# A change to a kernel

A Trainium2 kernel in Tile. Each change is traced through the code before it is run; then its result is given, and at the end why.

## The inputs

From the reference program:

~~~python
D_MODEL = 1024
BATCH = 1
SEQ = 512
DEPTH = 1
HEAD_DIM = 64
ROPE_THETA = 10000.0
NORM_EPS = 1e-6
NEG_INF = -1e30
DIFF_HEADS = 4
DIFF_V_DIM = 2 * HEAD_DIM
DIFF_WIDTH = DIFF_HEADS * DIFF_V_DIM
Q_BLOCK = 128
NSA_HEADS = 8
NSA_KV_GROUPS = 2
NSA_HEADS_PER_GROUP = NSA_HEADS // NSA_KV_GROUPS
NSA_WIDTH = NSA_HEADS * HEAD_DIM
KV_COLS = NSA_KV_GROUPS * HEAD_DIM
CMP_BLOCK = 32
CMP_STRIDE = 16
CMP_HIDDEN = 4 * HEAD_DIM
SLC_BLOCK = 64
SLC_TOPK = 16
WINDOW = 512
NSA_Q_BLOCK = 64
N_BRANCHES = 3
MIX_WIDTH = DIFF_WIDTH + NSA_WIDTH
IN_COLS = 2 * DIFF_HEADS * 2 * HEAD_DIM + DIFF_WIDTH + NSA_WIDTH + 6 * KV_COLS + NSA_HEADS * N_BRANCHES
D_FF = ((8 * D_MODEL + 3 * 256 - 1) // (3 * 256)) * 256
kernel_name = 'hybrid_diffattn_nsa_block'
_drawn_inputs = setup_inputs
def setup_inputs(seed: int = 0) -> dict:
    key = jax.random.key(seed)
    k = jax.random.split(key, 24)
    L = DEPTH
    def nrm(kk, shape, scale):
        return jax.random.normal(kk, shape, jnp.float32) * scale
    def gain(kk, n):
        return 1.0 + 0.05 * jax.random.normal(kk, (L, n), jnp.float32)
    cmp_in = CMP_BLOCK * HEAD_DIM
    return {
        'x': nrm(k[0], (BATCH, SEQ, D_MODEL), 1.0),
        'attn_pre_norm': gain(k[1], D_MODEL),
        'w_in': nrm(k[2], (L, D_MODEL, IN_COLS), D_MODEL ** -0.5),
        'lambda_q1': nrm(k[3], (L, HEAD_DIM), 0.1),
        'lambda_k1': nrm(k[4], (L, HEAD_DIM), 0.1),
        'lambda_q2': nrm(k[5], (L, HEAD_DIM), 0.1),
        'lambda_k2': nrm(k[6], (L, HEAD_DIM), 0.1),
        'diff_subln': gain(k[7], DIFF_V_DIM),
        'k_cmp_pos': nrm(k[8], (L, CMP_BLOCK, HEAD_DIM), 0.1),
        'k_cmp_w1': nrm(k[9], (L, cmp_in, CMP_HIDDEN), cmp_in ** -0.5),
        'k_cmp_w2': nrm(k[10], (L, CMP_HIDDEN, HEAD_DIM), CMP_HIDDEN ** -0.5),
        'v_cmp_pos': nrm(k[11], (L, CMP_BLOCK, HEAD_DIM), 0.1),
        'v_cmp_w1': nrm(k[12], (L, cmp_in, CMP_HIDDEN), cmp_in ** -0.5),
        'v_cmp_w2': nrm(k[13], (L, CMP_HIDDEN, HEAD_DIM), CMP_HIDDEN ** -0.5),
        'w_out': nrm(k[14], (L, MIX_WIDTH, D_MODEL), MIX_WIDTH ** -0.5),
        'attn_post_norm': gain(k[15], D_MODEL),
        'ffn_pre_norm': gain(k[16], D_MODEL),
        'w_gate': nrm(k[17], (L, D_MODEL, D_FF), D_MODEL ** -0.5),
        'w_up': nrm(k[18], (L, D_MODEL, D_FF), D_MODEL ** -0.5),
        'w_down': nrm(k[19], (L, D_FF, D_MODEL), D_FF ** -0.5),
        'ffn_post_norm': gain(k[20], D_MODEL),
    }
def setup_inputs(seed=0):
    import zlib
    import numpy as np
    out = dict(_drawn_inputs(seed))
    spreads = {}
    factors = {'lambda_q2': 200.0, 'k_cmp_pos': 22.89, 'lambda_q1': 3.63}
    for name, (base, spread) in spreads.items():
        noise = np.random.default_rng([zlib.crc32(name.encode()), seed]).standard_normal(out[name].shape)
        drawn = base * np.exp(spread * noise) if base else spread * noise
        out[name] = jnp.asarray(drawn.astype(out[name].dtype))
    for name, factor in factors.items():
        out[name] = (out[name] * factor).astype(out[name].dtype)
    return out
~~~

## The kernel

This version passes the check below. Parts that the changes do not touch are left out, as marked.

~~~python
from contextlib import ExitStack
import numpy as np
import concourse.bass as bass
import concourse.tile as tile
from concourse import mybir
from concourse._compat import with_exitstack
F32 = mybir.dt.float32
F32R = mybir.dt.float32r
BF16 = mybir.dt.bfloat16
AF = mybir.ActivationFunctionType
OP = mybir.AluOpType
AX = mybir.AxisListType
PSUM = bass.MemoryType.PSUM
P = 128
D_MODEL = 1024
SEQ = 512
NT = SEQ // P
NK = D_MODEL // P
HEAD_DIM = 64
HALF = HEAD_DIM // 2
ROPE_THETA = 10000.0
EPS = 1e-6
NEG_INF = -1e30
BIG = 3.0e38
DIFF_HEADS = 4
NSA_HEADS = 8
GROUPS = 2
HPG = NSA_HEADS // GROUPS
CMP_BLOCK = 32
CMP_STRIDE = 16
NCMP = (SEQ - CMP_BLOCK) // CMP_STRIDE + 1
NPAD = 32
CMP_HIDDEN = 4 * HEAD_DIM
NLH = CMP_BLOCK // 2
D_FF = ((8 * D_MODEL + 3 * 256 - 1) // (3 * 256)) * 256
NF = D_FF // P
LAM_INIT = 0.8 - 0.6 * float(np.exp(0.0))
NVG = 4 * HEAD_DIM + 3 * NSA_HEADS
DQ0, DK0, KCVC, DQ1, DK1, NQ0, KSKW, NQ1 = range(8)
SCALE = HEAD_DIM ** -0.5
WARM = 20
WARMX = 3
FIRST_PAIR = {"C": KCVC, "q0": DQ0, "k0": DK0, "n0": NQ0, "s": KSKW, "q1": DQ1, "k1": DK1, "n1": NQ1}
ORDER = (
    "C v1 q1 q0 k1 cv n1 W0 k0 n0 ck s v0 g W4 D0 D1 W1 N0 N1 N2 N3 W5 N4 W2 W3 N5 D2 M0 N6 W6 W7 M1 M2 M3 D3 F0 F1 N7"
)
HP = 400
POOL_LO = "157"
PSB = {"mm": 2, "sc": 3, "tr": 2, "av": 1}
MIX_A = (0, 1, 4, 5)
MIX_B = (2, 3, 6, 7)
NSC = "appp"
DSC = "pdpp"
RSB = "av"
CMPT = "mm"
BUFS = {"q": 2, "k": 4, "pt": 2, "c": 2, "o": 3}
LAST = 3
RAHEAD = 3
HOFF, HSLOTS = 8, 3
PRE, PAIRS = 4, 7
AHEAD, PRELEAD = 3, (2, 4, 5, 6, 7, 8, 9, 10, 11)
YPOS, YN = 3, 1
PB = 4
USE_W = "4"
HP2 = 1
NS = 36
WB = (3, 3, 3)
NB = {"big": 8, "ru": 2, "t21": 2}
HP3 = 60
PREE = "adad"
TRH = ("tr", "gu", "tr", "tr")
HIF = ()
HIT = ()
HIQ = ()
OTH = "a"
OTL = "p"
HIS = "d"
# ... lines 78 to 83 left out
):
    nc = tc.nc
    act, dve, pool, pe = nc.scalar, nc.vector, nc.gpsimd, nc.tensor
    def f32(ap):
        return ap.bitcast(F32)
    cpool = ctx.enter_context(tc.tile_pool(name="const", bufs=1))
    wpool = ctx.enter_context(tc.tile_pool(name="weights", bufs=3))
    dram = ctx.enter_context(tc.tile_pool(name="scratch", bufs=1, space=bass.MemoryType.DRAM))
    def load_w(src, w=1024):
        raw = wpool.tile([P, 1024], F32, tag="raw", name="wraw", bufs=WB[0])
        nc.sync.dma_start(raw[:, :w], src)
        return raw
    def to_r(eng, dst, src):
        if eng == "a":
            act.activation(dst, src, AF.Copy)
        else:
            dve.tensor_copy(dst, src)
    def split_slots():
        return [wpool.tile([P, 1024], F32R, tag=t, name="w" + t, bufs=b) for t, b in (("hi", WB[1]), ("lo", WB[2]))]
    def split_w(raw, w=1024, lo_eng=None, hi_eng="a"):
        hi, lo = split_slots()
        to_r(hi_eng, hi[:, :w], raw[:, :w])
        (lo_eng or dve).tensor_tensor(lo[:, :w], raw[:, :w], f32(hi[:, :w]), OP.subtract)
        return hi, lo
    eps = cpool.tile([P, 1], F32, name="eps")
    dve.memset(eps, EPS)
    last_exp = [None]
    def rsqrt_mean(outp, ss, scale, tag="h"):
        n = ss.shape[-1]
        v, y, t = (cpool.tile([P, n], F32, tag=f"rr{j}{tag}", name="rr", bufs=2) for j in range(3))
        act.activation(y, ss, AF.Ln, bias=eps, scale=scale)
        last_exp[0] = act.activation(y, y, AF.Exp, scale=-0.5)
        dve.tensor_scalar(v, ss, scale, EPS, OP.mult, OP.add)
        if n == 1:
            dve.scalar_tensor_tensor(t, y, y, v, OP.mult, OP.mult)
# ... lines 119 to 123 left out
    S = ctx.enter_context(tc.tile_pool(name="s", bufs=NS, side="left"))
    pad = ctx.enter_context(tc.tile_pool(name="pad", bufs=1, side="left"))
    pad.tile([P, 8], F32, name="pad")
    R = ctx.enter_context(tc.tile_pool(name="r", bufs=2, side="left"))
    tctx = ExitStack()
    T = tctx.enter_context(tc.tile_pool(name="t", bufs=2, side="right"))
    ident = cpool.tile([P, P], F32, name="ident")
    ident_r = T.tile([P, P], F32R, bufs=1, name="ident_r")
    ident_b = T.tile([P, P], BF16, bufs=1, name="ident_b")
    mask_b = T.tile([P, SEQ], BF16, bufs=1, name="mask_b")
    cmask_b = T.tile([P, NT * NPAD], BF16, bufs=1, name="cmask_b")
    sel = T.tile([P, 2 * NPAD], F32, bufs=1, name="sel")
    valid = T.tile([P, 1], F32, bufs=1, name="valid")
    ones = cpool.tile([P, 1], F32, name="ones")
    gc = cpool.tile([P, NK + 1], F32, name="gc")
    rstd = T.tile([P, NT], F32, bufs=1, name="rstd")
    nrstd = T.tile([P, NT], F32, bufs=1, name="nrstd")
    lam = T.tile([P, 1], F32, bufs=1, name="lam")
    gates = T.tile([P, NT, 3 * NSA_HEADS], F32, bufs=1, name="gates")
    kch = T.tile([P, GROUPS, NPAD], F32R, bufs=1, name="kch")
    kcl = T.tile([P, GROUPS, NPAD], F32R, bufs=1, name="kcl")
    vcs = T.tile([P, GROUPS, HEAD_DIM], F32R, bufs=1, name="vcs")
    psctx = ExitStack()
    PS = psctx.enter_context(tc.tile_pool(name="ps", bufs=2, space=PSUM))
    def sslot(name, dt=F32R):
        return S.tile([P, SEQ], dt, tag="s", name=name)
    TAGS = {"o": BUFS["o"], "c": BUFS["c"], "op": 1}
    def tslot(name, dt=F32, tag="c"):
        return T.tile([P, SEQ], dt, tag=tag, name=name, bufs=TAGS[tag])
    def ps(tag, name, dt=F32):
        return PS.tile([P, SEQ], dt, tag=tag, name=name, bufs=PSB[tag])
    act.preload_act_table_set("natural_log_exp_and_others")
    nc.sync.dma_start(gc, gcol)
    xh, xl = [], []
    raws = {}
    sqs = [None, None]
    def warm(n):
        for j in range(n):
            pe.matmul(warm_ps, warm_b[:, :P], warm_b, start=True, stop=True)
# ... lines 163 to 166 left out
    def rope_tile():
        return R.tile([P, 4, SEQ], F32R, tag="rope", name="rope")
    xraws = [None] * (NK // 2)
    def load_x(k):
        if k % 2 == 0:
            xraws[k // 2] = T.tile([P, 2, SEQ], F32R, tag="k", name="xraw", bufs=BUFS["k"])
        t = f32(xraws[k // 2][:, k % 2])
        nc.sync.dma_start(t, xT[:, k])
        h = sslot(f"xh{k}")
        act.activation(h, t, AF.Copy, scale=gc[:, k:k + 1])
        xh.append(h)
        if 0 < k < 4:
            for _ in range(WARMX):
                pe.matmul(warm_ps, h[:, :P], h, start=True, stop=True)
    def low_x(k):
        t = f32(xraws[k // 2][:, k % 2])
        l = sslot(f"xl{k}")
        dve.scalar_tensor_tensor(l, t, gc[:, k:k + 1], f32(xh[k]), OP.mult, OP.subtract)
        xl.append(l)
    def load_fm(m, split=False):
        raws[m] = load_w(wf[m])
        if split:
            raws[m] = split_w(raws[m])
# ... lines 190 to 206 left out
    cst = tslot("cst", tag="o")
    nc.sync.dma_start(cst, consts)
    dve.tensor_copy(ident, cst[:, 0:P])
    dve.tensor_copy(ident_r, cst[:, 0:P])
# ... lines 211 to 220 left out
    zero = T.tile([P, GROUPS], F32, bufs=1, name="zero")
# ... lines 222 to 224 left out
    for j in range(4):
        nc.sync.dma_start(rp[j], rope[:, j])
    ssum = ps("tr", "ssum")
    for i in range(NT):
        for j in range(2):
            pe.matmul(ssum[:, i:i + 1], sqs[j][:, i * P:(i + 1) * P], ones, start=(j == 0), stop=(j == 1))
    ssum = ssum[:, :NT]
    rsqrt_mean(rstd, ssum, 1.0 / D_MODEL)
    dve.tensor_scalar_mul(nrstd, rstd, -1.0)
    rb = ps("tr", "rb")
# ... lines 235 to 239 left out
    lv = sslot("lv", F32)
    nc.sync.dma_start(lv[:, :4 * HEAD_DIM], lamv.partition_broadcast(P))
    l2 = T.tile([P, 2], F32, bufs=1, name="l2")
    for j in range(2):
# ... lines 244 to 249 left out
    def fm_tile(m):
        hi, lo = raws.pop(m)
        pt = ps("mm", f"fm{m}")
        seq = [(hi, xh), (lo, xh), (hi, xl)]
        n = 0
        for w, xx in seq:
            for k in range(NK):
                pe.matmul(pt, w[:, k * P:(k + 1) * P], xx[k], start=(n == 0), stop=(n == 3 * NK - 1))
                n += 1
        return pt
    def rope_pair(pair, scale, c=None, s=None):
        c = cos if c is None else c
        s = sin if s is None else s
        wide = rope_tile()
        t2, t1, b, a = (f32(wide[:, j]) for j in range(4))
        for half, outs in enumerate((((t1, c), (a, s)), ((t2, s), (b, c)))):
            m = 2 * pair + half
            if m not in raws:
                load_fm(m, True)
            pt = fm_tile(m)
# ... lines 270 to 276 left out
    def qk_pair(pair, scale):
# ... lines 278 to 280 left out
        d = dram.tile([4, HALF, 4, SEQ], F32, name=f"qk{pair}")
# ... lines 282 to 286 left out
        dve.tensor_tensor(lo2, a, f32(hi2), OP.subtract)
        nc.sync.dma_start(d.rearrange("m d c t -> (m d) c t"), f32(wide))
        return d
    def load_q(d, m):
        q = T.tile([P, SEQ], F32R, tag="q", name="qst", bufs=BUFS["q"])
        nc.sync.dma_start(f32(q), d[m].rearrange("d c t -> (d c) t"))
        return q
    def load_k(d, m):
        kk = T.tile([P, 2, SEQ], F32R, tag="k", name="kst", bufs=BUFS["k"])
        src = d[m].rearrange("d (c h) t -> (d c) (h t)", h=2)
        dst = f32(kk).rearrange("(x r) h t -> r x (h t)", r=2)
        for r in range(2):
            nc.sync.dma_start(dst[r], src)
        return kk
    def cmp_pair():
        _, a, b, t1, t2 = rope_pair(KCVC, 1.0, ckv, skv)
        de = f32(rope_tile())[:, :2].rearrange("p x (y n) -> p x y n", y=2)
        dve.tensor_tensor(de[:, :, 0].rearrange("p r n -> p n r"), t1.rearrange("p (n r) -> p n r", r=2),
                          t2.rearrange("p (n r) -> p n r", r=2), OP.subtract)
        dve.tensor_tensor(de[:, :, 1].rearrange("p r n -> p n r"), a.rearrange("p (n r) -> p n r", r=2),
                          b.rearrange("p (n r) -> p n r", r=2), OP.add)
        d = dram.tile([2, GROUPS, HALF, 2, 2, SEQ // 2], F32, name="kcvc")
        nc.sync.dma_start(d.rearrange("v g d r c n -> (v g d) r c n"), de)
        return d
    def hie(tok):
        return "d" if tok in HIT else "a"
    def dv_half(c2):
        ws, res = [], []
        for c in range(2):
            raw = load_w(wdv[c2][:, 1024 * c:1024 * (c + 1)])
            ws.append(split_w(raw, hi_eng=hie(f"v{c2}")))
        for i in range(NT):
            pt = ps("mm", f"dv{i}")[:, :256]
# ... lines 320 to 331 left out
    def vg_proj():
# ... lines 333 to 354 left out
        g0 = gates[:, 0].rearrange("p (h b) -> p h b", b=3)[:, :, 0]
        dve.tensor_scalar(g0, g0, valid, None, OP.mult)
        return res
    def compress(d, v, w1, w2, posd, w2cols):
        xx = tslot("cx", tag="c")
        nc.sync.dma_start(xx.rearrange("p (g n) -> p g n", g=GROUPS), d[v].rearrange("g d r c n -> (d r c) g n"))
        pos = T.tile([P, NLH], F32, tag="pos", name="pos", bufs=2)
        nc.sync.dma_start(pos, posd.rearrange("(a d) l -> d a l", d=HALF))
        w2t = T.tile([P, 2, w2cols], F32, name=f"w2_{v}", bufs=1)
        if v:
            nc.sync.dma_start(w2t, w2)
        else:
            w2r = tslot("w2r", tag="c")[:, :2 * P].rearrange("p (j n) -> p j n", j=2)
            nc.sync.dma_start(w2r, w2)
            for j in range(2):
                act.activation(w2t[:, j].rearrange("p (d c r) -> p d c r", c=2, r=2),
# ... lines 371 to 374 left out
        for half in range(2):
            st = T.tile([P, 2, SEQ], F32R, tag="k", name="cst", bufs=BUFS["k"])
# ... lines 377 to 415 left out
        else:
# ... lines 417 to 419 left out
            for j in range(2):
                for g in range(GROUPS):
                    src = (slice(None), j, slice(g * NPAD, g * NPAD + NCMP))
                    bc = [P, 4, NCMP]
                    dve.tensor_tensor(hv[:, j, g, :, :NCMP], ptv[src].unsqueeze(1).to_broadcast(bc),
# ... lines 425 to 435 left out
    BASE = [0, 4, 7, 9]
    def softmax_map(q, kk, l):
        ptiles = []
        for grp in ((0, 1), (2,), (3,)):
            st = ps("sc", "sc")
            off = 0
            for i in grp:
# ... lines 443 to 448 left out
                nm = T.tile([P, 1], F32, tag="nm", name="nm", bufs=8)
                pt = T.tile([P, w], F32, tag=f"p{i}", name="p", bufs=PB)
# ... lines 451 to 454 left out
    def transpose_p(pts, pth, ptl):
        for js in ((0,), (1,), (2, 3)):
            tr = ps("tr", "tr")
            n = 0
            for j in js:
                for i in range(j, NT):
                    pe.transpose(tr[:, n * P:(n + 1) * P], pts[i][:, j * P:(j + 1) * P], ident)
                    n += 1
            sl = slice(BASE[js[0]], BASE[js[0]] + n)
            trv = tr[:, :n * P].rearrange("p (j q) -> p j q", q=P)
            act.activation(pth[:, sl], trv, AF.Copy)
            dve.tensor_tensor(ptl[:, sl], trv, f32(pth[:, sl]), OP.subtract)
    def row_mul(eng, p, l):
        if eng == "p":
            pool.tensor_tensor(p, p, l.to_broadcast(list(p.shape)), OP.mult)
        elif eng == "a":
            act.activation(p, p, AF.Copy, scale=l)
        else:
            dve.tensor_scalar(p, p, l, None, OP.mult)
    def new_pt():
        return [T.tile([P, 10, P], F32R, tag="pt" + n, name="pt" + n, bufs=BUFS["pt"]) for n in "hl"]
    def blocks(t, j):
        return t[:, BASE[j]:BASE[j] + NT - j].rearrange("p i q -> p (i q)")
    oth, otl = {}, {}
    def diff_head(*a):
        with tc.high_priority(offset=HP):
            diff_head_(*a)
    def nsa_head(*a):
        with tc.high_priority(offset=HP):
            nsa_head_(*a)
    def diff_head_(h, qd, kd, dv):
        l = T.tile([P, 2, NT], F32, tag="l", name="l", bufs=4)
# ... lines 487 to 491 left out
        dve.reciprocal(l, l)
        dve.tensor_scalar(l[:, 1], l[:, 1], lam, None, OP.mult)
        pth, ptl = new_pt()
        for i in range(NT):
# ... lines 496 to 513 left out
        rs = cpool.tile([P, NT], F32, tag="rs", name="rs", bufs=2)
# ... lines 515 to 523 left out
    def cmp_head(h, q, l):
# ... lines 525 to 532 left out
        nm = T.tile([P, NT], F32, tag="nmc", name="nmc", bufs=2)
        bc = [P, NT, NPAD]
        dve.tensor_reduce(nm, sv, AX.X, OP.max, negate=True)
        c = T.tile([P, P], F32, tag="pc", name="pc", bufs=2)
# ... lines 537 to 555 left out
    def nsa_head_(h, q, kst, vn, opair):
        g = h // HPG
        l = T.tile([P, 3, NT], F32, tag="l3", name="l3", bufs=4)
        def row_scale(b):
            dve.reciprocal(l[:, b], l[:, b])
            dve.tensor_tensor(l[:, b], l[:, b], gates[:, :, 3 * h + b], OP.mult)
# ... lines 562 to 593 left out
    def nsa(h, ksw, vn):
        if h % HPG == 0:
            kst[:] = [load_k(ksw, 2 * br + h // HPG) for br in range(2)]
        if h % 2 == 0:
            opair[0] = tslot("opair", tag="op")
        nsa_head(h, load_q(nq[h // HPG], h % HPG), kst, vn, opair[0])
    def load_wo(k, use_w=False, lo_eng=pool):
        raw = load_w(wo[k])
        if use_w:
            hi, lo = split_w(raw)
            wos[k] = [[t[:, c * SEQ:(c + 1) * SEQ] for c in range(2)] for t in (hi, lo)]
        else:
            wos[k] = split_s(raw, lo_eng)
    def split_s(raw, lo_eng):
        hl = [[sslot(f"ws{c}") for c in range(2)] for _ in range(2)]
        for c in range(2):
            to_r(HIS, hl[0][c], raw[:, c * SEQ:(c + 1) * SEQ])
            lo_eng.tensor_tensor(hl[1][c], raw[:, c * SEQ:(c + 1) * SEQ], f32(hl[0][c]), OP.subtract)
        return hl
    wos = [None] * NK
    mixp, mixw = [None] * (2 * NT), [None] * 2
    def mix_part(i, c):
        pt = ps("mm", "mixp")
        n = 0
        for k in MIX_A:
            for o, wi in ((oth, 0), (otl, 0), (oth, 1)):
                pe.matmul(pt, o[k][:, i * P:(i + 1) * P], wos[k][wi][c], start=(n == 0), stop=(n == 3 * len(MIX_A) - 1))
                n += 1
        if not i and not c:
            mixw[:] = [rope_tile() for _ in range(2)]
        mixp[2 * i + c] = f32(mixw[i // 2][:, 2 * (i % 2) + c])
        act.activation(mixp[2 * i + c], pt, AF.Copy)
    def mix_final(i, mix, kts, first, last):
        for c in range(2):
            n = 0
            for k in kts:
                for o, wi in ((oth, 0), (otl, 0), (oth, 1)):
                    pe.matmul(mix[c], o[k][:, i * P:(i + 1) * P], wos[k][wi][c],
                              start=(first and n == 0), stop=(last and n == 3 * len(kts) - 1))
                    n += 1
    kst, opair, nq = [], [None], [None, None]
    st = {}
    def step(tok):
# ... lines 637 to 667 left out
    def ff_weights(f, own=False):
        ws = []
        for w in (wg, wu):
            raw = load_w(w[f])
            ws.append(split_s(raw, dve) if own else split_w(raw))
        return ws
# ... lines 674 to 685 left out
    PO = ctx.enter_context(tc.tile_pool(name="po", bufs=1, space=PSUM, reuse_waits="tile"))
    A = ctx.enter_context(tc.tile_pool(name="a", bufs=1, side="right", reuse_waits="tile"))
    def big(name, dt=F32, tag="big"):
        return A.tile([P, D_MODEL], dt, tag=tag, name=name, bufs=NB[tag])
    def gain(j):
        t = big("gain", tag="ru")
        nc.sync.dma_start(t, grow[j].partition_broadcast(P))
        return t
    def wide(tag, name):
        return [PO.tile([P, SEQ], F32, tag=tag, name=name, bufs=4 if tag == "o" else 2) for _ in range(2)]
    g_post, g_pre = gain(0), gain(1)
    x2 = [big(f"x2_{i}") for i in range(NT)]
    for i in range(NT):
        nc.sync.dma_start(x2[i], x[i * P:(i + 1) * P])
    hth = A.tile([P, NK, SEQ], F32R, name="hth")
    htl = A.tile([P, NK, SEQ], F32R, name="htl")
    junk = {t: A.tile([P, SEQ], BF16, name="junk" + t, bufs=1) for t in "ab"}
    junk["c"] = junk["a"]
    def row_rsqrt(src, tag, also=None):
        ss = cpool.tile([P, 2], F32, tag="ss" + tag, name="ss", bufs=2)
        for c in range(2):
            act.activation(junk[tag], src[c], AF.Square, accum_out=ss[:, c:c + 1])
            if also and c == 0:
                also(c)
        dve.tensor_tensor(ss[:, 0:1], ss[:, 0:1], ss[:, 1:2], OP.add)
        r = cpool.tile([P, 1], F32, tag="rs" + tag, name="rs", bufs=2)
        rsqrt_mean(r, ss[:, 0:1], 1.0 / D_MODEL, tag)
        if also:
            also(1)
        return r
    CS = [slice(c * SEQ, (c + 1) * SEQ) for c in range(2)]
    HT = SEQ // 2
    def halves(t):
        return [t[:, sl] for sl in CS]
    mixt, us = [None] * NT, [None] * NT
    hraw = [None] * NT
    def norm_post(i, mix):
        mixt[i], us[i] = big("mixt"), big("u", tag="t21")
        m, u, x_ = halves(mixt[i]), halves(us[i]), halves(x2[i])
        for c in range(2):
            dve.tensor_tensor(m[c], mix[c], mixp[2 * i + c], OP.add)
            pool.tensor_tensor(u[c], m[c], g_post[:, CS[c]], OP.mult)
        r = row_rsqrt(m, "a")
        for c in range(2):
            dve.scalar_tensor_tensor(x_[c], u[c], r, x_[c], OP.mult, OP.add)
    scaled = [None]
    def norm_pre(i):
        u, x_ = halves(us[i]), halves(x2[i])
        m = halves(mixt[i])
        if PREE[i] == "a":
            for c in range(2):
                pool.tensor_tensor(u[c], x_[c], g_pre[:, CS[c]], OP.mult)
        r = row_rsqrt(x_, "b")
        for c in range(2):
            if PREE[i] == "a":
                act.activation(m[c], u[c], AF.Copy, scale=r)
            else:
                scaled[0] = dve.scalar_tensor_tensor(m[c], x_[c], r, g_pre[:, CS[c]], OP.mult, OP.mult)
        tr = wide(TRH[i], "trh")
        for c in range(2):
# ... lines 746 to 752 left out
        trs[i] = tr
    sums, raw4, trs = [], [None, None], [None] * NT
    def sum_alloc():
        for j in range(4):
            if j < 2:
                t = rope_tile().rearrange("p (s k) t -> p s (k t)", s=2)
                full = [t[:, s].rearrange("p (k t) -> p k t", t=HT) for s in range(2)]
            elif j == 2:
                full = [t[:, :4, HT:] for t in (hth, htl)]
            else:
                full = [big("hs", F32R).rearrange("p (k t) -> p k t", t=HT) for _ in range(2)]
            sums.append(([[t[:, k] for k in range(4)] for t in full], full))
    def h_sums_a(i):
        a21, a22 = trs[i + 2]
        hr = [f32(sslot("hr")) for _ in range(2)]
        for c in range(2):
            h_, l_ = (f32(t[:, 4 * c:4 * c + 4, i * P:(i + 1) * P]) for t in (hth, htl))
            dve.tensor_tensor(hr[c].rearrange("p (k t) -> p k t", t=P), h_, l_, OP.add)
        s1, s3 = (f32(sslot("s")) for _ in range(2))
        dve.tensor_tensor(s3, hr[0], a21, OP.subtract)
        act.activation(s1, a21, AF.Copy)
        dve.tensor_tensor(s1, s1, a22, OP.add)
        raw4[i] = hr, s1, s3
    def h_sums(i):
        hr, s1, s3 = raw4[i]
        s2, s4 = (f32(sslot("s")) for _ in range(2))
        dve.tensor_tensor(s2, s1, hr[0], OP.subtract)
        dve.tensor_tensor(s4, hr[1], s2, OP.subtract)
        raw4[i] = s3
        h_split(i, (0, s1), (1, s2), (3, s4))
    def h_split(i, *js):
        for j, s in js:
            h_, l_ = (t[:, :, i * P:(i + 1) * P] for t in sums[j][1])
            sv = s.rearrange("p (k t) -> p k t", t=P)
            act.activation(h_, sv, AF.Copy)
            dve.tensor_tensor(l_, sv, f32(h_), OP.subtract)
    ffr = [None] * NF
    def w_col(w, k):
        if isinstance(w, list):
            w, k = w[k // 4], k % 4
        return w[:, k * P:(k + 1) * P]
    def ff_gate(f, ws, s0, s1, tag):
        pts = wide(tag, "gu")
        for wi, w in enumerate(ws):
            pt = pts[wi][:, s0:s1]
            n = 0
            for ww, hx in ((w[0], hth), (w[0], htl), (w[1], hth)):
                for k in range(NK):
                    pe.matmul(pt, w_col(ww, k), hx[:, k, s0:s1],
                              start=(n == 0), stop=(n == 3 * NK - 1))
                    n += 1
        sl = ffr[f][:, s0:s1]
        with tc.issue_after(getattr(last_exp[0], "ins", last_exp[0])):
            act.activation(sl, pts[0][:, s0:s1], AF.Silu)
        dve.tensor_tensor(sl, sl, pts[1][:, s0:s1], OP.mult)
    def ht_block(t0, c):
        return [[t[:, 4 * c + k, t0:t0 + HT] for k in range(4)] for t in (hth, htl)]
    before = [None]
    def block_mul(pt, w, h, start=False):
        with ExitStack() as es:
            if before[0] is not None:
                es.enter_context(tc.issue_after(before[0]))
            n = 0
            for ww, hx in ((w[0], h[0]), (w[0], h[1]), (w[1], h[0])):
                for k in range(4):
                    m = pe.matmul(pt, ww[:, k * P:(k + 1) * P], hx[k], start=(start and n == 0),
                                  stop=(n == 11), skip_group_check=True)
                    n += 1
        before[0] = getattr(m, "ins", m)
    prep = {}
    def ff_prep(f):
        rg, ru, t21 = load_w(wg[f]), big("wu", tag="ru"), big("t21", tag="t21")
        nc.sync.dma_start(ru, wu[f])
        (b11, b21), (b12, b22) = halves(rg), halves(ru)
        (t2, t1), t3, t4 = halves(t21), b12, f32(sslot("t4"))
        ops = prep[f] = {}
        def operand(names, hl):
            for j, n in enumerate(names):
                ops[n] = [t[:, j * SEQ:(j + 1) * SEQ] for t in hl]
        def split(src, hi, lo):
            act.activation(hi, src, AF.Copy)
            dve.tensor_tensor(lo, src, f32(hi), OP.subtract)
            return hi, lo
        dve.tensor_tensor(t1, b12, b11, OP.subtract)
        dve.tensor_tensor(t2, b22, t1, OP.subtract)
        def home(odd):
            if f % 2 == odd:
                return split_slots()
            return big("wh", F32R), big("wl", F32R)
# ... lines 842 to 847 left out
    def ff_seven(f):
# ... lines 849 to 865 left out
        dve.tensor_tensor(cx, x, cx, OP.add)
        if late:
            late.pop()()
        def tail():
            for sl, c in ((lo, cy), (hi, cx)):
                last = act.activation(c[:, hi], c[:, hi], AF.Silu)
                dve.tensor_tensor(ffr[f][:, sl], c[:, lo], c[:, hi], OP.mult)
            if f == NF - 1:
                with tc.issue_after(getattr(last, "ins", last)):
                    act.preload_act_table_set("natural_log_exp_and_others")
        late.append(tail)
    late = []
    w0, w1 = st["F0"], st["F1"]
    for i in range(NT):
# ... lines 880 to 889 left out
    x2d = dram.tile([NT, P, D_MODEL], F32, name="x2d")
    for i in range(NT):
        nc.sync.dma_start(x2d[i], x2[i])
    sum_alloc()
    for f in range(2):
        ffr[f] = f32(sslot(f"ff{f}"))
    ff_gate(0, w0, 0, 256, "gu")
    ff_gate(1, w1, 0, 256, "o")
    with tc.issue_after(getattr(scaled[0], "ins", scaled[0])):
        for i in range(2):
            h_sums_a(i)
    ff_gate(0, w0, 256, SEQ, "o")
    ff_gate(1, w1, 256, SEQ, "gu")
    for i in range(2):
        h_sums(i)
    ffr[2] = f32(sslot("ff2"))
    w2 = ff_weights(2)
    ff_prep(3)
    ff_gate(2, w2, 0, SEQ, "o")
    for i in range(2):
        h_split(i, (2, raw4[i]))
    for f in range(3, NF):
        ffr[f] = f32(sslot(f"ff{f}"))
        if f < NF - 1:
            ff_prep(f + 1)
        ff_seven(f)
    late.pop()()
    L, H = slice(0, SEQ), slice(SEQ, D_MODEL)
    TL, TH = slice(0, HT), slice(HT, SEQ)
    queued = {}
    def q(eng, op, *a, **k):
        with ExitStack() as es:
            if eng in queued:
                es.enter_context(tc.issue_after(queued[eng]))
            r = getattr({"a": act, "d": dve}[eng], op)(*a, **k)
        r = r[-1] if isinstance(r, tuple) else r
        queued[eng] = getattr(r, "ins", r)
    def two(o, x, y, op=OP.subtract):
        q("d", "tensor_tensor", o, x, y, op)
    def pair(p):
        return PRE + 2 * p, PRE + 2 * p + 1
    raw, ops, nraw = {}, {}, [0]
    def next_raw():
        nraw[0] += 1
        if nraw[0] % 5 in (1, 3):
            return big("dr", tag="ru")
        return wpool.tile([P, D_MODEL], F32, tag="raw", name="dr", bufs=WB[0])
    def d_load(s):
        k, p = s
        t = next_raw()
        nc.sync.dma_start(t, wd[p if k == "d" else pair(p)[0]])
        raw[s] = t
        if k == "x":
            b21 = f32(sslot("b21"))
            nc.sync.dma_start(b21, wd[pair(p)[1]][:, L])
            raw[s] = t, b21
        elif k == "y":
            q1 = big("q1")
            nc.sync.dma_start(q1, wd[pair(p)[1]])
            raw[s] = t, q1
    def d_sums(s):
        k, p = s
        if k == "d":
            return
        a0, a1 = (ffr[f] for f in pair(p))
        if k == "x":
            r, b21 = raw[s]
            s1 = f32(sslot("s1"))[:, :HT]
            two(r[:, H], r[:, L], r[:, H])
            two(s1, a0[:, TH], a1[:, TH], OP.add)
            raw[s] = r, b21, s1
            return
        q0, q1 = raw[s]
        two(q0[:, H], q1[:, H], q0[:, H])
        two(a0[:, TH], a0[:, TL], a0[:, TH])
        two(q0[:, L], q0[:, L], q0[:, H], OP.add)
        two(a0[:, TL], a1[:, TH], a0[:, TH])
        two(q1[:, L], q1[:, L], q0[:, L])
        two(a1[:, TL], a1[:, TL], a0[:, TL])
    def h_slots(j):
        return [t.rearrange("p k t -> p (k t)")[:, HOFF + j * D_MODEL:HOFF + (j + 1) * D_MODEL] for t in (hth, htl)]
    def d_split(s):
        k, p = s
        if k == "d":
            if 0 < p < PRE:
                w = h_slots(p % HSLOTS)
            else:
                w = split_slots() if p < NF - 1 else (big("wh", F32R), big("wl", F32R))
            h = sslot("ffh"), sslot("ffl")
            parts = [(w, raw.pop(s), 1.0), (h, ffr[p], 1.0)]
            ops[s] = w, h
        elif k == "x":
            r, b21, s1 = raw.pop(s)
            a0, a1 = (ffr[f] for f in pair(p))
            w, b, a = split_slots(), (sslot("b21h"), sslot("b21l")), (big("ah", F32R), big("al", F32R))
            aj = [[t[:, j * HT:(j + 1) * HT] for t in a] for j in range(3)]
            parts = [(aj[0], a0[:, TL], 1.0), (w, r, 1.0), (aj[2], s1, -1.0), (aj[1], a1[:, TL], 1.0), (b, b21, 1.0)]
            ops[s] = aj, w, b
        else:
            q0, q1 = raw.pop(s)
            a0, a1 = (ffr[f] for f in pair(p))
            w0, w1 = (split_slots() if j >= HSLOTS else h_slots(j) for j in ((2 * p) % (HSLOTS + 3), (2 * p + 1) % (HSLOTS + 3)))
            h0, h1 = ((sslot("ah"), sslot("al")) for _ in range(2))
            parts = [(h0, a0, 1.0), (w0, q0, 1.0), (h1, a1, 1.0), (w1, q1, 1.0)]
            ops[s] = w0, w1, h0, h1
        for (hi, lo), src, sg in parts:
            q("a", "activation", hi, src, AF.Copy, scale=sg)
        for (hi, lo), src, sg in parts:
            if sg > 0:
                two(lo, src, f32(hi))
            else:
                q("d", "scalar_tensor_tensor", lo, src, sg, f32(hi), OP.mult, OP.subtract)
    def d_run(pt, a, b, start, stop):
        m = None
        for n, (x, y) in enumerate(((a[0], b[0]), (a[1], b[0]), (a[0], b[1]))):
            with tc.issue_after(before[0]):
                m = pe.matmul(pt, x, y, start=(start and n == 0), stop=(stop and n == 2), skip_group_check=True)
        before[0] = getattr(m, "ins", m)
    def d_block(pt, a, b, start, stop):
        for t in range(2):
            d_run(pt[t], [x[:, t * P:(t + 1) * P] for x in a], b, start, stop)
    dps = [big("dp", tag="t21"), big("dp", tag="t21")]
    pre = [("d", f) for f in range(PRE)]
    xs, ys = ([(k, p) for p in range(PAIRS)] for k in "xy")
    last = [("d", f) for f in range(PRE + 2 * PAIRS, NF)]
    steps, plan = pre + xs + ys + last, pre + xs[:YPOS] + ys[:YN] + xs[YPOS:] + ys[YN:] + last
    done = {"load": 0, "sums": 0, "split": 0}
    todo = {"load": d_load, "sums": d_sums, "split": d_split}
    def until(what, n):
        while done[what] < min(n, len(steps)):
            todo[what](plan[done[what]])
            done[what] += 1
    def ready(n):
        for j in range(done["split"], 1 + (n + 2 if n >= len(PRELEAD) else PRELEAD[n])):
            until("load", j + AHEAD)
            until("sums", j + 2)
            until("split", j + 1)
    ca, cb, cc, cd = (wide(t, "acc") for t in ("tr", "o", "gu", "o"))
    result = [[ca, cb], [cc, cd]]
    def d_plain(s, banks, first, end, order=((0, 0), (0, 1), (1, 0), (1, 1))):
        w, h = ops[s]
        for r, c in order:
            for t in range(2):
                i = 2 * r + t
                d_run(banks[r][c][t], [x[:, i * P:(i + 1) * P] for x in h], [x[:, CS[c]] for x in w],
                      first and (first is True or (r, c) in first), end)
    parts = [f32(rope_tile()) for _ in range(2)]
    c11, p5, u2, u3 = ([parts[j // 2][:, 2 * (j % 2) + t] for t in range(2)] for j in range(4))
    for n, s in enumerate(steps):
        ready(n)
        k, p = s
        if n < PRE:
            d_plain(s, [[cc, ca], [cb, cd]], n == 0, n == PRE - 1, ((0, 1), (1, 0), (1, 1), (0, 0)))
            if n == PRE - 1:
                d12, d21 = (halves(t) for t in dps)
                for d, src in ((d12, ca), (d21, cb)):
                    for t in range(2):
                        act.activation(d[t], src[t], AF.Copy)
        elif k == "x":
            (a11, a12, s1), w, b21 = ops.pop(s)
            first, end = p == 0, p == PAIRS - 1
            d_block(ca, a11, [t[:, L] for t in w], first, end)
            d_block(cb, s1, [t[:, H] for t in w], first, end)
            d_block(cc, a12, b21, False, end)
            if end:
                for src, o in ((cb, p5), (ca, c11)):
                    for t in range(2):
                        act.activation(o[t], src[t], AF.Copy)
                for src, o in ((cd, p5), (cc, c11)):
                    for t in range(2):
                        dve.tensor_tensor(o[t], src[t], o[t], OP.add)
        elif k == "y":
            w0, w1, h0, h1 = ops.pop(s)
            first, end = p == 0, p == PAIRS - 1
            def mul(pt, h, ts, w, cs, start):
                d_block(pt, [t[:, ts] for t in h], [t[:, cs] for t in w], start and first, end)
            mul(ca, h0, TL, w0, L, False)
            mul(cd, h0, TH, w0, H, True)
            mul(cb, h1, TL, w1, H, False)
            mul(cc, h1, TH, w1, L, True)
            if end:
                for t in range(2):
                    act.activation(u2[t], ca[t], AF.Copy)
                for t in range(2):
                    dve.tensor_tensor(u3[t], cd[t], u2[t], OP.add)
                for t in range(2):
                    dve.tensor_tensor(p5[t], u3[t], p5[t], OP.add)
                for o, d in ((u2, d12), (u3, d21)):
                    for t in range(2):
                        pool.dma_start(o[t], d[t], accum_op=OP.add)
        elif n < len(steps) - LAST:
            d_plain(s, result, s == last[0] and ((0, 0), (1, 1)), False, ((0, 1), (1, 0), (1, 1), (0, 0)))
    bases = [[c11, u2], [u3, p5]]
    g_ffn = gain(2)
    for i in range(NT):
        x2[i] = big("x2")
        nc.sync.dma_start(x2[i], x2d[i])
    queued.clear()
    banks = [(1, 1, 0), (0, 0, 0), (0, 1, 0), (0, 0, 1), (0, 1, 1), (1, 0, 0), (1, 1, 1), (1, 0, 1)]
    rows = [None] * NT
    gs = [[None] * 2 for _ in range(NT)]
    seen = [0] * NT
    def add_base(r, c, t):
        q("d", "tensor_tensor", result[r][c][t], result[r][c][t], bases[r][c][t], OP.add)
    for b in banks[:RAHEAD]:
        add_base(*b)
    for n, (r, c, t) in enumerate(banks):
        i, bank = 2 * r + t, result[r][c][t]
        for s in last[-LAST:]:
            w, h = ops[s]
            d_run(bank, [x[:, i * P:(i + 1) * P] for x in h], [x[:, CS[c]] for x in w], False, s == last[-1])
        if n + RAHEAD < len(banks):
            add_base(*banks[n + RAHEAD])
        if rows[i] is None:
            rows[i] = cpool.tile([P, 8], F32, tag="rrc", name="rr", bufs=2)
        m, v, y, e, f, _, s0, s1 = (rows[i][:, j:j + 1] for j in range(8))
        gs[i][c] = f32(sslot("ug"))
        q("a", "activation", junk["c"], bank, AF.Square, accum_out=s1 if seen[i] else s0)
        q("d", "scalar_tensor_tensor", gs[i][c], bank, -1.0, g_ffn[:, CS[c]], OP.mult, OP.mult)
        if not seen[i]:
            seen[i] = 1
            q("d", "tensor_scalar", m, s0, 4.0 / D_MODEL, 4.0 * EPS, OP.mult, OP.add)
            continue
        q("a", "activation", y, s1, AF.Ln, bias=m, scale=4.0 / D_MODEL)
        q("a", "activation", y, y, AF.Exp, scale=-0.5)
        q("d", "tensor_scalar", v, s1, 4.0 / D_MODEL, m, OP.mult, OP.add)
        q("d", "tensor_scalar", e, y, y, v, OP.mult, OP.mult)
        q("d", "tensor_scalar", f, e, -3.0, y, OP.add, OP.mult)
        for c2 in range(2):
            q("d", "scalar_tensor_tensor", gs[i][c2], gs[i][c2], f, halves(x2[i])[c2], OP.mult, OP.add)
            nc.sync.dma_start(out[i * P:(i + 1) * P, CS[c2]], gs[i][c2])
def _rope_tables():
    inv = (1.0 / (np.float32(ROPE_THETA) ** (np.arange(0, HEAD_DIM, 2, dtype=np.float32) / np.float32(HEAD_DIM))))
    ang = np.arange(SEQ, dtype=np.float32)[:, None] * inv.astype(np.float32)[None, :]
    tab = np.stack([np.cos(ang), np.sin(ang)]).astype(np.float32)
    tab = np.tile(tab.transpose(0, 2, 1), (2, P // HALF, 1))
    tab[2, P // 2:], tab[3, P // 2:] = 1.0, 0.0
    return np.ascontiguousarray(tab.transpose(1, 0, 2))
def _consts():
    c = np.zeros((P, SEQ), np.float32)
    r = np.arange(P)
    c[:, :P] = np.eye(P)
    c[:, P:2 * P] = np.where(r[None, :] > r[:, None], NEG_INF, 0.0)
    n = np.arange(NPAD)
    for i in range(NT):
        q = i * P + r
        bad = (CMP_STRIDE * n[None, :] + CMP_BLOCK - 1 > q[:, None]) | (n[None, :] >= NCMP)
        c[:, 2 * P + i * NPAD:2 * P + (i + 1) * NPAD] = np.where(bad, NEG_INF, 0.0)
    n2 = 2 * NCMP
    c[:2 * n2, 3 * P:3 * P + n2] = np.tile(np.eye(n2), (2, 1))
    c[:, 3 * P + n2] = r >= CMP_BLOCK - 1
    return c
def _layout(inp):
    a = {k: np.asarray(v) for k, v in inp.items()}
    x = a["x"][0]
    w = a["w_in"][0]
    res = {}
    res["xT"] = x.T.reshape(NK, P, SEQ).transpose(1, 0, 2)
    res["x"] = x
    off = np.cumsum([0, 512, 512, 512, 512, 128, 128, 128, 128, 128, 128])
    dq, dk, dvo, nqo, kc, vc, ks, vs, kw, vw, gt = [int(o) for o in off]
    H = HEAD_DIM
    bases = [
        [dq + H * m for m in range(4)], [dk + H * m for m in range(4)],
        [kc, kc + H, vc, vc + H],
        [dq + H * m for m in range(4, 8)], [dk + H * m for m in range(4, 8)],
        [nqo + H * m for m in range(4)], [ks, ks + H, kw, kw + H],
        [nqo + H * m for m in range(4, 8)],
    ]
    def kt(m):
        return m.reshape(NK, P, -1).transpose(1, 0, 2)
    tiles = []
    for b in bases:
        for half in range(2):
            cols = np.concatenate([np.arange(HALF) + s + HALF * half for s in b])
            tiles.append(kt(w[:, cols]).reshape(P, -1))
    res["wf"] = np.stack(tiles)
    res["wdv"] = np.stack([kt(w[:, dvo + 256 * c:dvo + 256 * (c + 1)]).reshape(P, -1) for c in range(2)])
    vcols = np.concatenate([np.arange(vs, vs + 128), np.arange(vw, vw + 128), np.arange(gt, gt + 24)])
    res["wvg"] = kt(w[:, vcols])
    res["wo"] = a["w_out"][0].reshape(NK, P, D_MODEL)
    for n, k in (("wg", "w_gate"), ("wu", "w_up")):
        res[n] = a[k][0].reshape(NK, P, D_FF // P, P).transpose(2, 1, 0, 3).reshape(-1, P, NK * P)
    res["wd"] = a["w_down"][0].reshape(-1, P, D_MODEL)
    for n, k in (("kw1", "k_cmp_w1"), ("vw1", "v_cmp_w1")):
        res[n] = a[k][0].reshape(NLH, P, CMP_HIDDEN).transpose(1, 0, 2)
    kw2 = a["k_cmp_w2"][0].reshape(2, P, H).transpose(1, 0, 2)
    res["kw2"] = np.concatenate([kw2, kw2], axis=2)
    res["vw2"] = a["v_cmp_w2"][0].reshape(2, P, H).transpose(1, 0, 2)
    res["kpos"] = a["k_cmp_pos"][0].reshape(NLH, P).T
    res["vpos"] = a["v_cmp_pos"][0].reshape(NLH, P).T
    res["gcol"] = np.concatenate([a["attn_pre_norm"][0].reshape(NK, P).T, a["diff_subln"][0][:, None]], axis=1)
    res["grow"] = np.stack([a["attn_post_norm"][0], a["ffn_pre_norm"][0], a["ffn_post_norm"][0]])
    res["lamv"] = np.concatenate([a[f"lambda_{n}"][0] for n in ("q1", "k1", "q2", "k2")])
    res["rope"] = _rope_tables()
    res["consts"] = _consts()
    return {k: np.ascontiguousarray(v) for k, v in res.items()}
def kernel(**inputs):
    import concourse.bacc as _bacc
    from concourse.bass_utils import run_bass_kernel_spmd as _run
    nc = _bacc.Bacc("TRN2", target_bir_lowering=False, num_devices=1)
    arrays, args = {}, []
    for name, a in _layout(inputs).items():
        arrays[f"in_{name}"] = a
        args.append(nc.dram_tensor(f"in_{name}", a.shape, mybir.dt.from_np(a.dtype), kind="ExternalInput").ap())
    o = nc.dram_tensor("out_0", (SEQ, D_MODEL), F32, kind="ExternalOutput").ap()
    with tile.TileContext(nc, schedule_with_timeline_sim=True) as tc:
        hybrid_block_kernel(tc, *args, o)
    r = _run(nc, [arrays], core_ids=[0])
    return r.results[0]["out_0"].reshape(1, SEQ, D_MODEL)
~~~

## The check

Each version is built for the chip and then run in the instruction-level simulator with its race detector on. The run must end, and the outputs must be finite and agree with the reference within bounds. A version can fail by a data race, a semaphore race, a deadlock, NaN or inf, wrong values, a read of memory that it has not written, or a refusal by the build. The simulator fills memory that was never written with NaN and refuses most reads of bytes that still belong to an earlier tile. Tile gives a tile its slot at its first write; tiles of one tag take their slots in the order in which the code first writes them, while other ready work may be reordered; a deadlock over slots is found when the kernel is built.

## Change 1, to the kernel above

~~~diff
--- before.py
+++ after.py
@@ -1091,6 +1091,11 @@
     seen = [0] * NT
     def add_base(r, c, t):
         q("d", "tensor_tensor", result[r][c][t], result[r][c][t], bases[r][c][t], OP.add)
+    def finish(i, f):
+        for c in range(2):
+            q("d", "scalar_tensor_tensor", gs[i][c], gs[i][c], f, halves(x2[i])[c], OP.mult, OP.add)
+            nc.sync.dma_start(out[i * P:(i + 1) * P, CS[c]], gs[i][c])
+    late = None
     for b in banks[:RAHEAD]:
         add_base(*b)
     for n, (r, c, t) in enumerate(banks):
@@ -1107,17 +1112,20 @@
         q("a", "activation", junk["c"], bank, AF.Square, accum_out=s1 if seen[i] else s0)
         q("d", "scalar_tensor_tensor", gs[i][c], bank, -1.0, g_ffn[:, CS[c]], OP.mult, OP.mult)
         if not seen[i]:
+            q("d", "tensor_scalar", m, s0, 4.0 / D_MODEL, 4.0 * EPS, OP.mult, OP.add)
+        if late:
+            finish(*late)
+            late = None
+        if not seen[i]:
             seen[i] = 1
-            q("d", "tensor_scalar", m, s0, 4.0 / D_MODEL, 4.0 * EPS, OP.mult, OP.add)
             continue
         q("a", "activation", y, s1, AF.Ln, bias=m, scale=4.0 / D_MODEL)
         q("a", "activation", y, y, AF.Exp, scale=-0.5)
         q("d", "tensor_scalar", v, s1, 4.0 / D_MODEL, m, OP.mult, OP.add)
         q("d", "tensor_scalar", e, y, y, v, OP.mult, OP.mult)
         q("d", "tensor_scalar", f, e, -3.0, y, OP.add, OP.mult)
-        for c2 in range(2):
-            q("d", "scalar_tensor_tensor", gs[i][c2], gs[i][c2], f, halves(x2[i])[c2], OP.mult, OP.add)
-            nc.sync.dma_start(out[i * P:(i + 1) * P, CS[c2]], gs[i][c2])
+        late = i, f
+    finish(*late)
 def _rope_tables():
     inv = (1.0 / (np.float32(ROPE_THETA) ** (np.arange(0, HEAD_DIM, 2, dtype=np.float32) / np.float32(HEAD_DIM))))
     ang = np.arange(SEQ, dtype=np.float32)[:, None] * inv.astype(np.float32)[None, :]
~~~

### Trace

1. The diff, hunk by hunk.
 - Hunk 1a adds `finish(i, f)`: two DVE `scalar_tensor_tensor` ops through `q("d", ...)` on `gs[i][c]`, `x2[i]` and `f`, plus two output DMAs.
 - Hunk 1b adds `late = None`, rebinding a name that earlier held a list.
 - Hunk 2a moves `m = s0 * 4/D_MODEL + 4*EPS` ahead of a new `if late: finish(*late)`, and the `seen[i] = 1; continue` after it.
 - Hunk 2b replaces the inline final loop by `late = i, f`, and adds one `finish(*late)` after the loop.
 - Touched: tag `rrc` in `cpool` (bufs=2), tag `s` (36 slots), `x2`, `out`, and the DVE order kept by `queued["d"]`. No PSUM bank and no shape changes.

2. The name `late`. The old list is used by `ff_seven` (`late.pop()()`, `late.append(tail)`), and is drained by the printed `late.pop()()` after the loop over `f`. The printed code calls `ff_seven` only before that point. Rebinding to None, then to a tuple, therefore meets no list operation. Inside `finish` the loop variable `c` is local, so the outer `c` survives. This closes.

3. Operand legality. `gs[i][c]` is an fp32 `s` slot of [128, 512], `f` is a [128, 1] column of `rows[i]`, and `halves(x2[i])[c]` is [128, 512] fp32 in SBUF. The operands are those of the removed lines, all start at partition 0, and the DMA goes from SBUF to DRAM on sync. Closed.

4. The visit order. `banks` holds (r, c, t), and `i = 2 * r + t`:
 - n=0: (1,1,0), i=2, first visit.
 - n=1: (0,0,0), i=0, first visit.
 - n=2: (0,1,0), i=0, second visit, sets late=(0, f0).
 - n=3: (0,0,1), i=1, first visit, with late set.
 - n=4: (0,1,1), i=1, second visit, sets late=(1, f1).
 - n=5: (1,0,0), i=2, second visit; finishes 1, sets late=(2, f2).
 - n=6: (1,1,1), i=3, first visit; finishes 2.
 - n=7: (1,0,1), i=3, second visit, sets late=(3, f3); the last `finish` follows the loop.
 Every row is finished exactly once, and both halves of `gs[i]` are written by then. For row 0, `gs[0][0]` comes from n=1 and `gs[0][1]` from n=2, both ahead of n=3. Values and coverage hold.

5. Do the `gs` slots suffice? At n=3 `gs[1][0]` is written while `gs[2][1]`, `gs[0][0]` and `gs[0][1]` live: four of these tiles. The old loop had finished row 0 by then, so the growth is two slots out of a 36-slot tag whose other late users are operand tiles. The total of older residents cannot be formed from the printed lines with certainty. This stays a small, unproven concern.

6. Is the stale value of `f` a danger? `late` holds the access pattern built for its own row; later trips rebind the Python names `m, v, y, e, f` without touching that pattern. The bytes stay valid as long as the tile `rows[i]` keeps its slot, which Tile extends to the last accessor. That moves the question to the slot count.

7. Lifetimes in tag `rrc`, bufs=2, before the change. `rows[2]` lives from n=0 to the end of n=5. `rows[0]` lives from n=1 to the end of n=2, since its last reader is the inline `scalar_tensor_tensor` with `f`. `rows[1]` then runs over n=3 and n=4, and `rows[3]` over n=6 and n=7. At most two are live, equal to bufs.

8. After the change, at n=3. `rows[i] is None` for i=1, so a third tile of `rrc` is requested. Its first write is `q("a", "activation", junk["c"], bank, AF.Square, accum_out=s1 if seen[i] else s0)`, into column s0. Slot one belongs to `rows[2]`, whose readers at n=5 are still to come. Slot two belongs to `rows[0]`, whose last readers are now the two `finish(0, f0)` ops, because they read `f`. Other `cpool` tags cannot lend a slot: `rsqrt_mean` uses `rr{j}{tag}` with a digit j, never `rrc`.

9. Can `finish(0, f0)` run ahead of that Square? The DVE order recorded at n=3 through `q("d", ...)` is: `add_base(*banks[6])`, the `scalar_tensor_tensor` that writes `gs[1][0]`, then `tensor_scalar(m, s0, ...)` because `not seen[1]`, then the two `finish` ops. Each `q` call enters `tc.issue_after(queued[eng])`, so each new DVE instruction gets an edge from the one before it. The first `finish` op is thus held behind `tensor_scalar(m, s0, ...)`. The scheduler may reorder other ready work, but not across that edge.

10. What does `tensor_scalar(m, s0, ...)` need? It reads `s0` and writes `m`, both columns of `rows[1]`. Its input is the accumulator output of the Square at n=3, so it waits for that Square, and the Square waits for a `rrc` slot. Writing out the circle:
 - Square (n=3) needs a slot, which is the release of `rows[0]`.
 - The release of `rows[0]` needs both `finish(0, f0)` ops.
 - `finish(0, f0)` comes after `tensor_scalar(m, s0)` by `issue_after`.
 - `tensor_scalar(m, s0)` needs the Square (n=3).

11. Can the other slot break the circle? `rows[2]` is released only after n=5 and its `finish` at n=6. Its `v`, `e`, `f` ops on DVE at n=5 stand later in the same `queued["d"]` chain, and its Square and Ln at n=5 stand later in the `queued["a"]` chain, behind the n=3 Square. No other holder of the tag exists. The circle is therefore closed on every schedule; it does not depend on timing.

12. The other places, briefly. At n=6 `rows[3]` would meet the same pattern with row 2: its m op stands before `finish(2, f2)`, though by then the slot of `rows[1]` would be free after the `finish` at n=5. So n=3 is the only stuck point. The output DMAs write disjoint rows and columns of `out`, so they add no race.

13. Weighing. The slot circle at n=3 is certain and is met while the kernel is scheduled, before any value is produced. The extra `s` slots of step 5 are only possible trouble and come second. Forecast: the build reports a deadlock over the two `rrc` slots, with row 1's Square waiting for a slot held by row 0's deferred finish.

Verdict before the run: it deadlocks (chance of passing: 4 in 100).

### Result

The version deadlocked.

~~~text
DeadlockException: Deadlock detected!
Tile rr_7490 (needed by I-7492, InstActivation from kernel.py::924) is waiting for a slot of tag 'rrc' of pool 'const' (bufs=2); all of that tag's slots are held by rr_7442, rr_7457.
If the tiles on a line above must be live at the same time, raise bufs= for their tag or give some of them another tag.
  line 1204, in kernel: with tile.TileContext(nc, schedule_with_timeline_sim=True) as tc:
~~~

## Trying a fix

Steps 8 to 11 found it: rr_7490 is rows[1], whose Square I-7492 waits; rr_7442 and rr_7457 are rows[2] and rows[0], both of bufs=2. Only the deferred f keeps rows[0]; its own tile in the matching two-slot tag rsb frees rrc without more space.

~~~diff
--- before.py
+++ after.py
@@ -1124,4 +1124,5 @@
         q("d", "tensor_scalar", v, s1, 4.0 / D_MODEL, m, OP.mult, OP.add)
         q("d", "tensor_scalar", e, y, y, v, OP.mult, OP.mult)
+        f = cpool.tile([P, 1], F32, tag="rsb", name="rs", bufs=2)
         q("d", "tensor_scalar", f, e, -3.0, y, OP.add, OP.mult)
         late = i, f
~~~

rows[0] now ends with the op that writes f at n=2, ahead of row 1's Square, so the circle opens while m stays before finish. Tag rsb already has two [P, 1] slots, and row_rsqrt's readers are done. f2 waits for finish at n=3, f3 for finish at n=5; both stand earlier. The eight gs tiles beside six last operands fit 36 slots. A hidden later fault is the remaining small risk. Chance of passing: 92 in 100.

The patched version passed the check.

The pass confirms that giving `f` its own tile opens the circle while `tensor_scalar(m, s0, ...)` stays ahead of `finish`; the patched version was not run on a chip. The patch cures the fault, adds no order between the rows beyond the reuse of two `rsb` slots, and keeps the whole change. Placing the `m` operation after `finish` was not run, and would not by itself open the circle: the `scalar_tensor_tensor` that writes `gs[1][0]` reads the same PSUM bank as row 1's Square, Tile makes the later of the two engines' accesses to that bank wait for the earlier, and `finish` is queued behind that operation as well.

## Why change 1 failed

The rule is in the code and in the message: the slots of a tag must cover the tiles that must be live at the same time. A first write may wait for a slot, but the release of that slot must not in turn depend on that write. Before the change the inline readers of `f` ended row 0 in its own trip, before row 1's first write, so two slots were enough.

On a chip. The build stops while the instructions are being ordered, so no program exists and nothing reaches a chip.

The trace in hindsight. The forecast was right, by the real cause. Steps 8 to 11 decided it and hold. Step 5 left the slots of tag `s` unsummed; the patched version keeps the same deferred `finish` and the same 36 slots and passes the check, so that doubt is settled. The message prints tile names but no row numbers; which rows hold the slots follows from the loop.

To carry over. When a tile's last read is deferred to a later trip, recount the tiles of its tag live at the next first write, and check whether the deferred read is queued behind an operation that needs that write.
